# A change to a kernel

A Trainium2 kernel in raw Bass for eight cores. Each change is traced through the code before it is run; then its result is given, and at the end why.

## The inputs

From the reference program:

~~~python
D_MODEL = 1024
BATCH = 32
SEQ = 2048
DEPTH = 1
MIX_WIDTH = D_MODEL
POOL_WIDTH = MIX_WIDTH // 2
POOL_WINDOWS = (2, 4, 8, 16)
POOL_GROUPS = len(POOL_WINDOWS)
POOL_CH = POOL_WIDTH // POOL_GROUPS
SGU_WIDTH = MIX_WIDTH - POOL_WIDTH
SGU_HEADS = 4
SGU_HD = SGU_WIDTH // SGU_HEADS
CHUNK = 128
IN_COLS = POOL_WIDTH + 2 * SGU_WIDTH
D_FF = int(math.ceil((8 * D_MODEL / 3) / 256) * 256)
LN_EPS = 1e-5
DEEPNORM_ALPHA = float((2.0 * DEPTH) ** 0.25)
DEEPNORM_BETA = float((8.0 * DEPTH) ** -0.25)
kernel_name = "hybrid_pool_sgu_deepnorm_layer"
def setup_inputs(seed: int = 0) -> dict:
    key = jax.random.key(seed)
    ks = jax.random.split(key, 16)
    f32 = jnp.float32
    def nrm(k, shape, scale):
        return jax.random.normal(k, shape, f32) * scale
    return {
        "x": jax.random.normal(ks[0], (BATCH, SEQ, D_MODEL), f32),
        "w_in": nrm(ks[1], (DEPTH, D_MODEL, IN_COLS), D_MODEL ** -0.5),
        "pool_w": nrm(ks[2], (DEPTH, POOL_GROUPS, POOL_CH, POOL_CH), POOL_CH ** -0.5),
        "pool_scale": 1.0 + nrm(ks[3], (DEPTH, POOL_WIDTH), 0.1),
        "sgu_ln_g": 1.0 + nrm(ks[4], (DEPTH, SGU_WIDTH), 0.01),
        "sgu_ln_b": nrm(ks[5], (DEPTH, SGU_WIDTH), 0.01),
        "sgu_w": nrm(ks[6], (DEPTH, SGU_HEADS, CHUNK, CHUNK), CHUNK ** -0.5),
        "sgu_b": 1.0 + nrm(ks[7], (DEPTH, SGU_HEADS, CHUNK), 0.01),
        "w_out": nrm(ks[8], (DEPTH, MIX_WIDTH, D_MODEL), MIX_WIDTH ** -0.5 * DEEPNORM_BETA),
        "ln1_g": 1.0 + nrm(ks[9], (DEPTH, D_MODEL), 0.01),
        "ln1_b": nrm(ks[10], (DEPTH, D_MODEL), 0.01),
        "w_gate_up": nrm(ks[11], (DEPTH, D_MODEL, 2 * D_FF), D_MODEL ** -0.5),
        "w_down": nrm(ks[12], (DEPTH, D_FF, D_MODEL), D_FF ** -0.5 * DEEPNORM_BETA),
        "ln2_g": 1.0 + nrm(ks[13], (DEPTH, D_MODEL), 0.01),
        "ln2_b": nrm(ks[14], (DEPTH, D_MODEL), 0.01),
    }
~~~

## The kernel

This version passes the check below. Parts that the changes do not touch are left out, as marked.

~~~python
import numpy as np
from contextlib import ExitStack
import concourse.bass as bass
import concourse.mybir as mybir
from concourse.bass_utils import run_bass_kernel_spmd
F32 = mybir.dt.float32
F16 = mybir.dt.float16
AF = mybir.ActivationFunctionType
ALU = mybir.AluOpType
N_CORES = 8
D = 1024
SEQ = 2048
TOK = 4 * SEQ
T = 1024
NT = TOK // T
# ... lines 16 to 25 left out
    def up(self, event):
        self.value += self.step
        self.when[event] = self.value
        return self.sem, self.step
    def at(self, event):
        return self.sem, self.when.get(event, 1)
class Banks:
    def __init__(self, full, free):
        self.full, self.free, self.bank = full, free, {}
    def room(self, b):
        return self.free[b].sem, self.full[b].value
    def fill(self, b, event):
        self.bank[event] = b
        return self.full[b].up(event)
# ... lines 40 to 43 left out
    def emptied(self, event):
        b = self.bank.get(event, 0)
        return self.free[b].sem, self.full[b].at(event)[1]
# ... lines 47 to 49 left out
    def wait_ge(self, sem, value):
        if value > self.passed.get(id(sem), 0):
            self.passed[id(sem)] = value
            self.engine.wait_ge(sem, value)
class Rehearsal:
    def then_inc(self, sem, step):
        return self
    def wait_ge(self, sem, value):
        return self
# ... lines 59 to 62 left out
IN_SLOT = {0: 1, 1: 2, 4: 3, 5: 4, 2: 5, 3: 6}
OUT_SLOT = (4, 5, 6, 0)
PHASES = (0, 1, 4, 5, 3, 6, 2)
DN_BLOCK = {0: 0, 1: 1, 2: 2, 5: 3, 3: 4, 4: 5, 6: 6}
XB, YB = (5, 6, 7, 4), (0, 1, 2, 3)
PLAIN_BANKS = (5, 6, 7, 4, 0, 1, 2, 3)
PLAIN = tuple((dh, k0, min(k0 + 2, NH)) for dh in range(2) for k0 in range(0, NH, 2))
KPARTS = ((0, 4), (4, 8), (8, 11))
# ... lines 71 to 74 left out
A_HALF = NJ * 1024
# ... lines 76 to 90 left out
def build_nc():
# ... lines 92 to 95 left out
    xT_d = din("xT", [NT, 2, 128, 4096])
    w_in_d = din("w_in", [6, 128, 2048])
# ... lines 98 to 101 left out
    sbB_d = din("sgu_bB", [128, 512])
# ... lines 103 to 121 left out
    with ExitStack() as es:
        def sb(name, shape, dt):
            return es.enter_context(nc.sbuf_tensor("sb_" + name, list(shape), dt))
        aR = sb("a", [128, 2 * NJ * 512], F16)
        hT = sb("hT", [128, 7 * 2048], F16)
        H = sb("h", [128, 12, D], F32)
        M = sb("mix", [128, 8, T], F16)
        XS = sb("xs", [128, 8192], F16)
        ring = sb("ring", [128, 7 * 2048], F16)
        g1B = sb("g1B", [128, D], F32)
        b1B = sb("b1B", [128, D], F32)
        g2B = sb("g2B", [128, D], F32)
        b2B = sb("b2B", [128, D], F32)
        Bsg = sb("Bsg", [128, 4, 128], F32)
        wsT = sb("wsT", [128, 4, 128], F16)
        ident = sb("ident", [128, 128], F16)
        g1T = sb("g1T", [128, 8], F32)
        b1T = sb("b1T", [128, 8], F32)
        sgT = sb("sgT", [128, 4], F32)
        scaleT = sb("scaleT", [128, 4], F32)
        cw = sb("cw", [128, 4, 16], F32)
        halo = sb("halo", [128, 4, 16], F16)
        ylast = sb("ylast", [128, 4], F32)
        nhalf = sb("nhalf", [128, 8], F32)
        st = sb("st", [128, 24, 8], F32)
        stv = sb("stv", [128, 8, 12], F32)
        junk = sb("junk", [128, D], F16)
        ps = es.enter_context(nc.psum_tensor("ps", [128, 8, 512], F32))
# ... lines 150 to 153 left out
        def landed(name):
            return signal(name, 16)
        banks = Banks([signal(f"bank{b}_full") for b in range(8)], [signal(f"bank{b}_free") for b in range(8)])
        plain_used = signal("plain_weights_used")
        ring_in = [landed(f"ring{s}_loaded") for s in range(7)]
        ring_cast = [landed(f"ring{s}_cast") for s in range(7)]
# ... lines 160 to 165 stand in the diff
        const_in = {n: landed("const_" + n) for n in (
            "ident", "sgT", "scaleT", "cw", "g1T", "b1T", "sguw", "mask", "sb", "bs", "poolw", "outp", "outs",
            "g1B", "b1B", "g2B", "b2B")}
        in_out = [landed(f"win{c}_stored") for c in range(6)]
        wout_out = [landed(f"wout{q}_stored") for q in range(4)]
        prep_in = [landed(f"prep{i}_loaded") for i in range(2)]
        prep_out = [landed(f"prep{i}_stored") for i in range(2)]
# ... lines 173 to 178 left out
        v_pool = signal("dve_pooled")
# ... lines 180 to 182 left out
        v_sgu = signal("dve_gated")
# ... lines 184 to 193 left out
        def hv(region, byte_lo, n):
            return region[:, byte_lo // 2: byte_lo // 2 + n]
        xp = hv(aR, XP_O, 4 * XP_W).rearrange("p (g t) -> p g t", g=4)
        yv = fv(aR, Y_O, T)
        uv = hv(aR, U_O, 4 * T).rearrange("p (h t) -> p h t", h=4)
        zv = hv(aR, Z_O, 8 * 512).rearrange("p (b c) -> p b c", b=8)
        z16 = [hv(aR, i * 2048, D) for i in range(4)] + [hv(hT, 24576, D), hv(hT, 26624, D), hv(aR, A_HALF, D),
                                                        hv(aR, A_HALF + 2048, D)]
        Xh = [XS[:, h * 4096:(h + 1) * 4096].rearrange("p (k t) -> p k t", k=8) for h in range(2)]
        foldW = hv(hT, 20480, 4096).rearrange("p (d g c) -> p d g c", d=2, g=4)
        wsg = H[:, 8:10, :].rearrange("p a c -> p (a c)").bitcast(F16).rearrange("p (d h c) -> p d h c", d=2, h=4)
        woutp = H[:, 10:12, :].rearrange("p a c -> p (a c)").bitcast(F16)
        poolw16 = hv(hT, 9216, 512)
        def rw(s, lo=0, hi=2048):
            return ring[:, s * 2048 + lo: s * 2048 + hi]
        def blk(s, i, n=1):
            return ring[:, s * 3584 + i * 512: s * 3584 + (i + n) * 512]
        def hTv(n, k0=0, k1=4):
            return hT[:, HB[n] * 2048 + k0 * 512: HB[n] * 2048 + k1 * 512]
        def av(half, j):
            return hv(aR, half * A_HALF + j * 1024, 512)
        def gv(b):
            return fv(hT, 12288 + (b % 4) * 2048, 512)
# ... lines 217 to 219 left out
        def tensor(e):
            w = Waits(e)
            turn = [0]
            def next_bank():
                turn[0] += 1
# ... lines 225 to 248 stand in the diff
                                   start=k == 0, stop=k == 7, skip_group_check=True)
                ins.then_inc(*banks.fill(bank, (kind, mt, c, half)))
            def transposes(mt, half, n):
                k = TR_ORDER[n]
                bank = next_bank()
                w.wait_ge(*banks.room(bank))
                w.wait_ge(*const_in["ident"].at(0))
                w.wait_ge(*a_z.at((mt, half * 4 + 3)))
                pv = ps[:, bank, :].bitcast(F16)
# ... lines 258 to 264 stand in the diff
                w.wait_ge(*banks.room(bank))
                for h in range(4):
# ... lines 267 to 272 stand in the diff
                    for g in range(4):
                        bank = next_bank()
                        w.wait_ge(*banks.room(bank))
                        o = g * 1024 + dh * 512
                        e.matmul(ps[:, bank, :], lhsT=poolw16[:, g * 128:(g + 1) * 128], rhs=woutp[:, o:o + 512], start=True,
# ... lines 278 to 297 stand in the diff
                                transposes(prev, done // 8, done % 8)
                                done += 1
            def gate(mt, half, h, bank):
                w.wait_ge(*v_z.at((mt, half * 4 + 3)))
                w.wait_ge(*v_set.at("wsT"))
                w.wait_ge(*banks.room(bank))
                for q in range(4):
# ... lines 305 to 333 stand in the diff
                                      5: (3, "T1", j % 3, False), 7: (4, "T3", 3, True), 3: (6, "B22", j % 3, False),
                                      4: (5, "T4", 3, False)}[name]
                w.wait_ge(*banks.room(bank))
                if i in (0, 1, 5) or mt > 1:
# ... lines 338 to 340 left out
                if j == 0:
                    if of[0] == "B":
                        for k in range(4):
                            w.wait_ge(*banks.emptied(("tr", mt, int(of == "B22"), k + (0 if of == "B11" else 4))))
# ... lines 345 to 348 left out
                for k in range(4):
                    ins = e.matmul(ps[:, bank, :], lhsT=wv[:, k, :], rhs=h[:, k, :], start=first and k == 0, stop=k == 3,
                                   skip_group_check=True)
                ins.then_inc(*banks.fill(bank, ("gu", mt, j, name)))
            def gate_up_stage(mt, down):
                gated = 0
                for name, j in gu_order():
                    product(mt, name, j)
                    if name in (2, 3) and mt < LAST and gated < 8 and j + (name == 3) >= 3:
                        gate(mt + 1, gated // 4, gated % 4, 5 + gated % 3)
                        gated += 1
                    if j + (name not in (1, 2, 6)) == NJ:
                        next(down)
            def down_phase(mt, at):
                prod = PHASES[at]
                of = {0: (aR, A11), 1: (aR, A12), 4: (aR, A11), 5: (aR, A21), 3: (hT, E1), 6: (aR, A22), 2: (aR, A12)}[prod]
                fill = XB if at % 2 == 0 else YB
                first = at in (0, 1, 3)
                for k0, k1 in KPARTS if at == 0 else ((0, NH),):
                    for i in range(4):
                        bank = fill[i]
                        if k0 == 0:
                            w.wait_ge(*banks.room(bank))
                        if at == 0:
                            w.wait_ge(*v_gu.at(("a1", mt, k1 - 1)))
                        elif at == 1:
                            w.wait_ge(*v_gu.at(("a1", mt, NJ - 1)))
                        elif at == 5:
# ... lines 377 to 379 left out
                        for k in range(k0, k1):
                            if k % 4 == 0:
                                w.wait_ge(*ring_in[dn_slot(at * 3 + k // 4)].at(("dn", mt, at * 3 + k // 4)))
                            ins = e.matmul(ps[:, bank, :], lhsT=hv(of[0], of[1] + k * 1024 + i * 256, 128),
                                           rhs=rw(dn_slot(at * 3 + k // 4), (k % 4) * 512, (k % 4 + 1) * 512),
                                           start=first and k == 0, stop=k == NH - 1, skip_group_check=True)
                        if k1 == NH:
                            ins.then_inc(*banks.fill(bank, ("dn", mt, prod, i)))
# ... lines 388 to 391 left out
            def plain_down_stage():
                for g, (dh, k0, k1) in enumerate(PLAIN):
                    s = dn_slot(g)
                    n = k1 - k0
                    rv = rw(s, 0, n * 1024).rearrange("p (k b c) -> p k b c", k=n, b=2)
                    for b in range(8):
                        bank = PLAIN_BANKS[b]
                        if k0 == 0:
                            w.wait_ge(*banks.room(bank))
                        w.wait_ge(*ring_cast[s].at(("plain", g, n - 1)))
                        for k in range(k0, k1):
                            for x in range(2):
                                f = k + NH * (x if dh == 0 else 1 - x)
                                w.wait_ge(*v_gu.at((("a1", "a2")[b // 4], 0, f)))
                                ins = e.matmul(ps[:, bank, :], lhsT=hv(aR, (b // 4) * A_HALF + f * 1024 + (b % 4) * 256, 128),
                                               rhs=rv[:, k - k0, x, :], start=k == 0 and x == 0, stop=k == NH - 1 and x == 1,
                                               skip_group_check=True)
                        if k1 == NH:
                            ins.then_inc(*banks.fill(bank, ("dn", 0, dh, b)))
                        elif b == 7:
# ... lines 412 to 419 stand in the diff
                down = plain_down_stage() if mt == 0 else down_stage(mt)
                gate_up_stage(mt, down)
                for _ in down:
# ... lines 423 to 430 left out
        def scalar(e):
            w = Waits(e)
            def v_gelu(mt, b):
# ... lines 434 to 436 left out
                elif mt == 1:
                    w.wait_ge(*v_z.at((0, b + 4)))
                e.activation(out=gv(b), in_=ps[:, b, :], func=AF.Gelu).then_inc(*banks.empty(("v", mt, b)))
            def xp_copy(mt, g, half):
                key = ("xp", mt, g, half)
                w.wait_ge(*banks.filled(key))
                e.activation(out=xp[:, g, 16 + half * 512:528 + half * 512], in_=ps[:, banks.bank.get(key, 0), :],
                             func=AF.Copy).then_inc(*banks.empty(key))
            def u_gelu(mt, c, half):
                key = ("u", mt, c, half)
                w.wait_ge(*banks.filled(key))
                e.activation(out=uv[:, c, half * 512:half * 512 + 512], in_=ps[:, banks.bank.get(key, 0), :],
                             func=AF.Gelu).then_inc(*banks.empty(key))
            def transposed(mt, half, n):
                k = TR_ORDER[n]
                key = ("tr", mt, half, k)
                w.wait_ge(*banks.filled(key))
                w.wait_ge(*const_in["g1T"].at(0))
                w.wait_ge(*const_in["b1T"].at(0))
                to = ("B11", "T3")[half] if k < 4 else ("B21", "B22")[half]
                pv = ps[:, banks.bank.get(key, 0), :].bitcast(F16)
# ... lines 458 to 472 left out
            def folded():
                for dh in range(2):
                    for g in range(4):
                        key = ("fold", dh, g)
                        w.wait_ge(*banks.filled(key))
                        e.activation(out=foldW[:, dh, g, :], in_=ps[:, banks.bank.get(key, 0), :],
# ... lines 479 to 501 left out
            def gate_up_stage(mt):
                for name, j in gu_order():
# ... lines 504 to 508 left out
                    if name == 1:
                        w.wait_ge(*banks.filled(key))
                        e.activation(out=s1, in_=ps[:, bank, :], func=AF.Copy).then_inc(*banks.empty(key))
                    elif name == 2:
                        w.wait_ge(*banks.emptied(key))
# ... lines 514 to 516 left out
                    elif name == 6:
                        w.wait_ge(*banks.filled(key))
                        if j >= 2:
                            w.wait_ge(*banks.emptied(("gu", mt, j - 2, 4)))
                        e.activation(out=s2, in_=ps[:, bank, :], func=AF.Copy).then_inc(*banks.empty(key))
                    elif name == 5:
                        w.wait_ge(*banks.filled(key))
                        if j >= 2:
                            w.wait_ge(*banks.emptied(("gu", mt, j - 2, 7)))
                        e.activation(out=s4, in_=ps[:, bank, :], func=AF.Copy).then_inc(*banks.empty(key))
                    elif name == 3:
# ... lines 528 to 530 left out
                        e.activation(out=l2, in_=ps[:, bank, :], func=AF.Silu).then_inc(*banks.empty(key))
# ... lines 532 to 550 left out
        def vector(e):
            w = Waits(e)
            def setup():
                w.wait_ge(*const_in["sguw"].at(0))
                w.wait_ge(*const_in["mask"].at(0))
                e.tensor_tensor(out=wsT[:].rearrange("p h t -> p (h t)"), in0=fv(hT, 0, 512), in1=fv(hT, 2048, 512),
                                op=ALU.mult).then_inc(*v_set.up("wsT"))
                w.wait_ge(*const_in["poolw"].at(0))
                w.wait_ge(*const_in["scaleT"].at(0))
                for g in range(4):
                    e.tensor_scalar(out=poolw16[:, g * 128:(g + 1) * 128], in0=fv(hT, 7168, 512)[:, g * 128:(g + 1) * 128],
                                    scalar1=scaleT[:, g:g + 1], scalar2=1.0 / WINDOWS[g], op0=ALU.mult,
                                    op1=ALU.mult).then_inc(*v_set.up(("poolw", g)))
            def bias_table():
                w.wait_ge(*banks.filled(("bsg",)))
                w.wait_ge(*const_in["bs"].at(0))
                e.tensor_tensor(out=Bsg[:].rearrange("p h t -> p (h t)"), in0=ps[:, banks.bank.get(("bsg",), 0), :],
                                in1=fv(hT, 5120, 512), op=ALU.add).then_inc(*banks.empty(("bsg",)))
            def v_stats(mt, b):
                w.wait_ge(*banks.emptied(("v", mt, b)))
# ... lines 571 to 573 left out
            def v_normal(mt, b):
                w.wait_ge(*p_vrstd.at((mt, b // 2)))
                e.tensor_scalar(out=zv[:, b, :], in0=gv(b), scalar1=stv[:, b, 6:7], scalar2=stv[:, b, 9:10],
                                op0=ALU.subtract, op1=ALU.mult).then_inc(*v_z.up((mt, b)))
            def pooled(mt, g):
                width = WINDOWS[g]
                odd = mt % 2
                w.wait_ge(*banks.emptied(("xp", mt, g, 0)))
                w.wait_ge(*banks.emptied(("xp", mt, g, 1)))
                w.wait_ge(*p_halo.at(("pad", mt, g)))
                if odd:
                    w.wait_ge(*v_pool.at(("last", mt - 1, g)))
                if g:
                    w.wait_ge(*v_pool.at((mt, g - 1)))
                e.tensor_tensor_scan(out=yv, data0=xp[:, g, 16:1040], data1=xp[:, g, 16 - width:1040 - width],
                                     initial=ylast[:, g:g + 1] if odd else 0.0, op0=ALU.add,
                                     op1=ALU.subtract).then_inc(*v_pool.up(("scan", mt, g)))
                w.wait_ge(*v_pool.at(("scan", mt, g)))
                if not odd:
                    e.tensor_copy(out=ylast[:, g:g + 1], in_=yv[:, T - 1:T]).then_inc(*v_pool.up(("last", mt, g)))
                    w.wait_ge(*const_in["cw"].at(0))
                    e.tensor_tensor(out=yv[:, 0:16], in0=yv[:, 0:16], in1=cw[:, g, :],
                                    op=ALU.mult).then_inc(*v_pool.up(("start", mt, g)))
                    w.wait_ge(*v_pool.at(("start", mt, g)))
                e.scalar_tensor_tensor(out=M[:, g, :], in0=xp[:, g, 16:1040], scalar=-float(width), in1=yv, op0=ALU.mult,
                                       op1=ALU.add).then_inc(*v_pool.up((mt, g)))
            def token_sums(mt, a):
                for n, x, y in (("T1", "T3", "B11"), ("T2", "B22", "T1"), ("T3", "B22", "T3"), ("T4", "B21", "T2")):
                    if n == "T1":
                        for k in (a, a + 1, a + 4, a + 5):
                            w.wait_ge(*banks.emptied(("tr", mt, 0, k)))
                            w.wait_ge(*banks.emptied(("tr", mt, 1, k)))
                    elif n in ("T2", "T4"):
                        w.wait_ge(*v_tsum.at((mt, "T1" if n == "T2" else "T2", a)))
                    if n == "T4":
# ... lines 609 to 626 stand in the diff
            def residual(mt, b, dh, key, scale, total_row):
                hh = H[:, row_slot(mt, b), dh * 512:(dh + 1) * 512]
                accum = {} if total_row is None else {"accum_out": st[:, total_row, dh:dh + 1]}
                w.wait_ge(*banks.filled(key))
                e.scalar_tensor_tensor(out=hh, in0=hh, scalar=scale, in1=ps[:, banks.bank.get(key, 0), :], op0=ALU.mult,
                                       op1=ALU.add, **accum).then_inc(*banks.empty(key))
            def mean(of, mt, b, row, keys):
                for key in keys:
                    w.wait_ge(*banks.emptied(key))
                e.tensor_scalar(out=st[:, row, 2:3], in0=st[:, row, 0:1], scalar1=st[:, row, 1:2], scalar2=-1.0 / D,
                                op0=ALU.add, op1=ALU.mult).then_inc(*v_mean.up((of, mt, b)))
            def affine(of, mt, b):
# ... lines 639 to 641 left out
                w.wait_ge(*const_in["g1B" if of == 1 else "g2B"].at(0))
                w.wait_ge(*const_in["b1B" if of == 1 else "b2B"].at(0))
# ... lines 644 to 646 left out
                e.scalar_tensor_tensor(out=H[:, s, :], in0=H[:, s, :], scalar=st[:, row, 2:3], in1=gB[:], op0=ALU.add,
                                       op1=ALU.mult).then_inc(*v_aff.up(("half", of, mt, b)))
                yield
                w.wait_ge(*p_rstd.at((of, mt, b // 4)))
                w.wait_ge(*v_aff.at(("half", of, mt, b)))
# ... lines 652 to 656 left out
                    yield from affine(of, mt, b)
            def input_stage(mt, prev, spare):
                for b in range(8):
                    v_stats(mt, b)
# ... lines 661 to 676 stand in the diff
                    token_sums(prev, 0)
                    token_sums(prev, 2)
            def output_stage(mt, spare):
                for n in range(16):
                    dh, b = n // 4 % 2, n // 8 * 4 + n % 4
                    row = (mt % 2) * 8 + b
                    if dh == 0:
                        w.wait_ge(*rows_in[row_slot(mt, b)].at((mt, b)))
                    residual(mt, b, dh, ("out", mt, b, dh), ALPHA, row)
                    if dh == 1:
# ... lines 687 to 712 left out
            def gate_up_stage(mt, spare):
# ... lines 714 to 716 left out
                gates = 0
                for name, j in gu_order():
                    q = j % 2
                    s1, s2, s4 = fv(XS, S1O + q * 2048, 512), fv(XS, S2O + q * 2048, 512), fv(XS, S4O + q * 2048, 512)
                    l1, l2 = hv(XS, SL1O + q * 1024, 512), hv(XS, SL2O + q * 1024, 512)
                    a1, a2 = av(0, j), av(1, j)
                    key = ("gu", mt, j, name)
                    if name == 2:
                        w.wait_ge(*banks.filled(key))
                        w.wait_ge(*banks.emptied(("gu", mt, j, 1)))
                        e.tensor_tensor(out=s1, in0=ps[:, 4, :], in1=s1, op=ALU.add).then_inc(*banks.empty(key))
                    elif name == 7:
                        w.wait_ge(*banks.filled(key))
                        w.wait_ge(*banks.emptied(("gu", mt, j, 5)))
                        e.tensor_tensor(out=a2, in0=ps[:, 3, :], in1=s4, op=ALU.add).then_inc(*banks.empty(key))
                        if mt <= 1 and j + 2 < NJ:
                            weight_sums(mt, j + 2)
                        elif mt > 1 and (j < 2 or j >= 6):
                            next(spare, None)
                    elif name == 3:
                        w.wait_ge(*banks.emptied(key))
                        w.wait_ge(*banks.emptied(("gu", mt, j, 7)))
                        e.tensor_tensor(out=a2, in0=a2, in1=l2, op=ALU.mult).then_inc(*v_gu.up(("a2", mt, j)))
                    elif name == 4:
                        w.wait_ge(*banks.filled(key))
                        w.wait_ge(*banks.emptied(("gu", mt, j, 6)))
                        if j == 12 and mt < LAST and mt % 2:
                            w.wait_ge(*p_halo.at(("halo", mt + 1, 3)))
                        e.tensor_tensor(out=a1, in0=ps[:, 3, :], in1=s2, op=ALU.add).then_inc(*banks.empty(key))
                        w.wait_ge(*banks.emptied(key))
                        w.wait_ge(*a_gu.at(("l1", mt, j)))
                        e.tensor_tensor(out=a1, in0=a1, in1=l1, op=ALU.mult).then_inc(*v_gu.up(("a1", mt, j)))
                        if mt == 1 and j % 2 == 0:
                            down_sums(j // 2)
# ... lines 751 to 756 stand in the diff
                    pass
            def hidden_sum(mt, prod, out, in0, in1, op):
                for f0, f1 in KPARTS:
                    n = (f1 - f0) * 512
                    o = f0 * 1024
                    ins = e.tensor_tensor(out=hv(out[0], out[1] + o, n), in0=hv(in0[0], in0[1] + o, n),
                                          in1=hv(in1[0], in1[1] + o, n), op=op)
                    ins.then_inc(*v_asum.up((mt, prod) if f1 == NH else (mt, prod, f0)))
            def down_stage(mt):
# ... lines 766 to 769 left out
                hidden_sum(mt, 3, (hT, E1), (aR, A21), (aR, A22), ALU.add)
# ... lines 771 to 775 left out
                hidden_sum(mt, 4, (aR, A11), (hT, E1), (aR, A11), ALU.subtract)
                w.wait_ge(*v_asum.at((mt, 4)))
                for i in range(4):
                    w.wait_ge(*banks.emptied(("dn", mt, 0, i)))
# ... lines 780 to 785 left out
                for i in range(4):
                    w.wait_ge(*banks.emptied(("dn", mt, 5, i)))
                    residual(mt, 4 + i, 1, ("dn", mt, 3, i), 1.0, 20 + i)
                for i in range(4):
                    w.wait_ge(*banks.emptied(("dn", mt, 4, i)))
# ... lines 791 to 800 left out
            def plain_down_stage():
                for b in range(8):
                    w.wait_ge(*v_aff.at((1, 0, b)))
                for dh in range(2):
                    for b in range(8):
                        residual(0, b, dh, ("dn", 0, dh, b), ALPHA, 16 + b)
                for b in (4, 5, 6, 7, 0, 1, 2, 3):
                    mean(2, 0, b, 16 + b, [("dn", 0, 0, b), ("dn", 0, 1, b)])
                return affines(2, 0, (4, 5, 6, 7, 0, 1, 2, 3))
            def chain(first, second):
                yield from first
# ... lines 812 to 819 stand in the diff
                early = affines(2, mt - 1, range(4)) if mt > 1 else nothing
                gate_up_stage(mt, chain(early, affines(1, mt, range(8))))
                late = plain_down_stage() if mt == 0 else down_stage(mt)
                if mt < LAST:
# ... lines 824 to 834 left out
        def gpsimd(e):
# ... lines 836 to 861 left out
            def pad(mt, g):
# ... lines 863 to 866 left out
                else:
                    e.memset(xp[:, g, 0:16], 0.0).then_inc(*p_halo.up(("pad", mt, g)))
                    w.wait_ge(*banks.emptied(("xp", mt, g, 1)))
# ... lines 870 to 875 left out
            def load_x(mt, half):
                e.dma_start(out=XS[:, half * 4096:half * 4096 + 2048],
                            in_=xT_d[mt, half, :, 0:2048]).then_inc(*x_in[half * 2].up(mt))
                e.dma_start(out=XS[:, half * 4096 + 2048:half * 4096 + 4096],
# ... lines 880 to 885 stand in the diff
                    w.wait_ge(*banks.filled(("gu", 0, j - 4, 4)))
                    w.wait_ge(*gu_out[s][0].at((0, j - 4)))
                else:
# ... lines 889 to 893 left out
            def load_plain(g):
                dh, k0, k1 = PLAIN[g]
# ... lines 896 to 900 left out
                elif PLAIN[g - 7][2] == NH:
# ... lines 902 to 904 left out
                rv = rw(s, 0, (k1 - k0) * 1024).rearrange("p (k b c) -> p k b c", k=k1 - k0, b=2)
                for k in range(k0, k1):
                    e.dma_start(out=rv[:, k - k0, :, :],
                                in_=w_dn_d[k, :, 2 * dh:2 * dh + 2, :]).then_inc(*ring_cast[s].up(("plain", g, k - k0)))
            def load_prep(k):
                if k < 2:
                    for b in range(4):
                        w.wait_ge(*rows_out[b].at((0, b)))
                else:
# ... lines 914 to 933 stand in the diff
            w.wait_ge(*banks.filled(("u", 0, 3, 1)))
            load_x(1, 0)
            load_x(1, 1)
# ... lines 937 to 947 left out
            for mt in range(NT):
                if mt == 0:
                    for j in range(4, NJ):
                        load_gate_up(j)
                    for g in range(12):
                        load_plain(g)
                        if g == 6:
                            w.wait_ge(*v_gu.at(("a1", 0, NJ - 1)))
                            load_x(2, 0)
                            load_x(2, 1)
                elif mt + 2 < NT:
                    w.wait_ge(*v_gu.at(("a1", mt, NJ - 1)))
                    w.wait_ge(*banks.filled(("dn", mt, PHASES[2], 0)))
                    load_x(mt + 2, 0)
                    w.wait_ge(*banks.filled(("dn", mt, PHASES[4], 0)))
                    load_x(mt + 2, 1)
# ... lines 964 to 973 left out
        def sync(e):
            w = Waits(e)
            def const(name, dst, src):
                e.dma_start(out=dst, in_=src).then_inc(*const_in[name].up(0))
            def load_row(mt, b):
# ... lines 979 to 981 left out
                elif mt == 1 and b < 4:
# ... lines 983 to 985 left out
                elif mt == 2 and b < 4:
# ... lines 987 to 992 left out
            def store_row(mt, b):
                s = row_slot(mt, b)
                r0 = mt * T + b * 128
# ... lines 996 to 1002 stand in the diff
                if c in (0, 1, 4):
                    if mt == 2:
                        w.wait_ge(*banks.filled(("dn", 0, 1, 7)))
                    else:
                        w.wait_ge(*banks.filled(("dn", mt - 2, PHASES[6], 3)))
                else:
                    w.wait_ge(*banks.filled(("out", mt - 1, 7, 1 if c == 3 else 0)))
                w.wait_ge(*in_out[c].at(0))
                e.dma_start(out=rw(s), in_=scr_in[c]).then_inc(*ring_in[s].up(("in", mt, c)))
            def load_out(mt, q):
                s = OUT_SLOT[q]
# ... lines 1014 to 1021 left out
                e.dma_start(out=rw(s), in_=scr_out[q]).then_inc(*ring_in[s].up(("out", mt, q)))
            def load_down(mt, i):
                s = dn_slot(i)
                at, part = i // 3, i % 3
                k0, k1 = KPARTS[part]
# ... lines 1027 to 1034 left out
                if mt == 1:
                    for k in range(k0, k1):
                        w.wait_ge(*prep_out[k % 2].at(k))
                e.dma_start(out=rw(s, 0, (k1 - k0) * 512),
                            in_=scr_dn[DN_BLOCK[PHASES[at]], :, k0 * 512:k1 * 512]).then_inc(*ring_in[s].up(("dn", mt, i)))
            def gate_up_room(mt, j):
                if j >= 4:
                    w.wait_ge(*banks.filled(("gu", mt, j - 4, 4)))
                elif mt < LAST:
# ... lines 1044 to 1074 left out
                w.wait_ge(*v_wsum.at((1, j, 6)))
                e.dma_start(out=scr_gu[j, :, 3072:3584], in_=blk(s, 6)).then_inc(*gu_out[s][3].up((1, j)))
            def store_prep(k):
                for i in (4, 5, 3, 6):
# ... lines 1079 to 1085 stand in the diff
            const("sguw", fv(hT, 0, 512).rearrange("p (h t) -> p h t", h=4), sguwT_d)
            const("mask", fv(hT, 2048, 512).rearrange("p (h t) -> p h t", h=4), maskT_d)
            const("sgT", sgT[:], sgT_d)
            const("bs", fv(hT, 5120, 512).rearrange("p (h t) -> p h t", h=4), bsB_d)
# ... lines 1090 to 1095 left out
            for dh in range(2):
                for g in range(4):
                    w.wait_ge(*banks.emptied(("fold", dh, g)))
                e.dma_start(out=scr_out[dh * 2], in_=foldW[:, dh].rearrange("p g c -> p (g c)")).then_inc(*wout_out[dh * 2].up(0))
                w.wait_ge(*const_in["outs"].at(0))
                e.dma_start(out=scr_out[dh * 2 + 1], in_=wsg[:, dh].rearrange("p h c -> p (h c)")).then_inc(*wout_out[dh * 2 + 1].up(0))
# ... lines 1102 to 1106 left out
            for mt in range(NT):
# ... lines 1108 to 1127 left out
                elif 1 < mt < LAST:
# ... lines 1129 to 1135 left out
                if mt < LAST:
# ... lines 1137 to 1140 left out
                    if mt + 2 < NT:
                        load_in(mt + 2, 0)
                        load_in(mt + 2, 1)
# ... lines 1144 to 1147 left out
                    if mt + 2 < NT:
                        load_in(mt + 2, 4)
                        for c in (5, 2, 3):
                            load_in(mt + 2, c)
# ... lines 1152 to 1242 left out
~~~

## The check

Each version is built for the chip and then run in the instruction-level simulator with its race detector on. The run must end, and the outputs must be finite and agree with the reference within bounds. A version can fail by a data race, a semaphore race, a deadlock, NaN or inf, wrong values, a read of memory that it has not written, or a refusal by the build. The simulator fills memory that was never written with NaN and refuses most reads of bytes that still belong to an earlier tile. The race detector takes semaphore waits and drains, with what follows from them, as order. Queue order serves between TensorE's matmuls and transposes, except in the row-tile case below; on another engine it does not order a compute instruction's write after an earlier compute instruction's read, whatever the distance. It also counts as data races, when nothing orders them, two engines on one PSUM bank and 32-partition quadrant, reads included; two matmuls from different row tiles of one tiling mode into one bank and quadrant; and two Pool instructions in which different Q7 cores both read or both write the same 16 partitions, the cores being counted from each operand's start partition. A wait on an engine's compute instruction covers its earlier compute instructions. Most reads of SBUF or PSUM bytes last written under another tensor's name are refused, padding included.

## Change 1, to the kernel above

~~~diff
--- before.py
+++ after.py
@@ -160,6 +160,7 @@
         gu_cast = [[landed(f"gu{s}_cast{p}") for p in range(2)] for s in range(4)]
         gu_in = [[landed(f"gu{s}_loaded{p}") for p in range(2)] for s in range(4)]
         gu_out = [[landed(f"gu{s}_stored{p}") for p in range(4)] for s in range(4)]
+        first_in = [landed(f"first{k}_cast") for k in range(8)]
         x_in = [landed(f"x{i}_loaded") for i in range(4)]
         rows_in = [landed(f"row{s}_loaded") for s in range(12)]
         rows_out = [landed(f"row{s}_stored") for s in range(12)]
@@ -225,24 +226,33 @@
                 return (turn[0] - 1) % 8
             def weights_in(mt, c):
                 return (ring_cast if mt < 2 else ring_in)[IN_SLOT[c]].at(("in", 0 if mt == 1 else mt, c))
-            def v_block(mt, b, bank, k0=0, k1=8):
-                if k0 == 0:
-                    w.wait_ge(*banks.room(bank))
-                for k in range(k0, k1):
+            def v_product(mt, b, k):
+                return e.matmul(ps[:, b, :], lhsT=Xh[b // 4][:, k, (b % 4) * 128:(b % 4) * 128 + 128],
+                                rhs=rw(IN_SLOT[k // 4], (k % 4) * 512, (k % 4) * 512 + 512), start=k == 0, stop=k == 7,
+                                skip_group_check=True)
+            def v_block(mt, b):
+                w.wait_ge(*banks.room(b))
+                for k in range(8):
                     if k % 4 == 0:
-                        w.wait_ge(*weights_in(mt, k // 4))
+                        if mt > 1:
+                            w.wait_ge(*weights_in(mt, k // 4))
                         w.wait_ge(*x_in[(b // 4) * 2 + k // 4].at(mt))
-                    ins = e.matmul(ps[:, bank, :], lhsT=Xh[b // 4][:, k, (b % 4) * 128:(b % 4) * 128 + 128],
-                                   rhs=rw(IN_SLOT[k // 4], (k % 4) * 512, (k % 4) * 512 + 512), start=k == 0, stop=k == 7,
-                                   skip_group_check=True)
-                if k1 == 8:
-                    ins.then_inc(*banks.fill(bank, ("v", mt, b)))
+                    ins = v_product(mt, b, k)
+                ins.then_inc(*banks.fill(b, ("v", mt, b)))
+            def first_v():
+                for k in range(8):
+                    w.wait_ge(*first_in[k].at("x"))
+                    for b in range(8):
+                        ins = v_product(0, b, k)
+                        if k == 7:
+                            ins.then_inc(*banks.fill(b, ("v", 0, b)))
             def channels(mt, kind, c, half):
                 chunk = c // 2 + (4 if kind == "xp" else 2)
                 bank = next_bank()
                 w.wait_ge(*banks.room(bank))
                 w.wait_ge(*weights_in(mt, chunk))
-                w.wait_ge(*x_in[half * 2 + 1].at(mt))
+                if mt:
+                    w.wait_ge(*x_in[half * 2 + 1].at(mt))
                 wv = rw(IN_SLOT[chunk]).rearrange("p (k c) -> p k c", k=8)
                 for k in range(8):
                     ins = e.matmul(ps[:, bank, :], lhsT=wv[:, k, (c % 2) * 128:(c % 2) * 128 + 128], rhs=Xh[half][:, k, :],
@@ -258,7 +268,7 @@
                 for q in range(4):
                     ins = e.transpose(pv[:, q * 128:(q + 1) * 128], z16[half * 4 + q][:, k * 128:(k + 1) * 128], ident[:])
                 ins.then_inc(*banks.fill(bank, ("tr", mt, half, k)))
-            def setup():
+            def bias_products():
                 bank = next_bank()
                 w.wait_ge(*const_in["sb"].at(0))
                 w.wait_ge(*v_set.at("wsT"))
@@ -267,6 +277,7 @@
                     ins = e.matmul(ps[:, bank, h * 128:(h + 1) * 128], lhsT=hv(hT, 4096, 512)[:, h * 128:(h + 1) * 128],
                                    rhs=wsT[:, h, :], start=True, stop=True, skip_group_check=True)
                 ins.then_inc(*banks.fill(bank, ("bsg",)))
+            def fold_products():
                 w.wait_ge(*v_set.at(("poolw", 3)))
                 w.wait_ge(*const_in["outp"].at(0))
                 for dh in range(2):
@@ -278,20 +289,20 @@
                                  stop=True, skip_group_check=True).then_inc(*banks.fill(bank, ("fold", dh, g)))
             def input_stage(mt, prev):
                 if mt == 0:
-                    for k0 in (0, 4):
-                        for b in range(4):
-                            v_block(mt, b, b, k0, k0 + 4)
-                    for b in range(4, 8):
-                        v_block(mt, b, b)
+                    first_v()
                 else:
                     for b in range(8):
-                        v_block(mt, b, b)
+                        v_block(mt, b)
                 turn[0] = 0
                 done = 0
                 for n in range(16):
+                    if mt == 0 and n == 8:
+                        bias_products()
+                        for m in range(8):
+                            gate(0, m // 4, m % 4, next_bank())
                     channels(mt, "xp" if n < 8 else "u", n % 8 // 2, n % 2)
                     if mt == 0 and n == 11:
-                        setup()
+                        fold_products()
                     if prev is not None and n >= 3:
                         for _ in range(1 if n < 9 else 2):
                             if done < 16:
@@ -305,29 +316,42 @@
                     ins = e.matmul(ps[:, bank, q * 128:(q + 1) * 128], lhsT=zv[:, half * 4 + q, h * 128:(h + 1) * 128],
                                    rhs=wsT[:, h, :], start=True, stop=True, skip_group_check=True)
                 ins.then_inc(*banks.fill(bank, ("sg", mt, h, half)))
+            def output_chain(mt, b, dh, bank, ks):
+                if ks[0] == 0 or mt == 0 and ks[0] == 4:
+                    w.wait_ge(*banks.room(bank))
+                for k in ks:
+                    if mt == 0:
+                        wk = foldW[:, dh, k, :] if k < 4 else wsg[:, dh, k - 4, :]
+                    else:
+                        wk = rw(OUT_SLOT[dh * 2 + k // 4], (k % 4) * 512, (k % 4) * 512 + 512)
+                    ins = e.matmul(ps[:, bank, :], lhsT=M[:, k, b * 128:(b + 1) * 128], rhs=wk, start=k == (0 if mt else 4),
+                                   stop=k == (7 if mt else 3), skip_group_check=True)
+                if ks[-1] == (7 if mt else 3):
+                    ins.then_inc(*banks.fill(bank, ("out", mt, b, dh)))
+            def first_output_stage():
+                w.wait_ge(*const_in["outs"].at(0))
+                for half in range(2):
+                    chains = [(n, half * 4 + n % 4, n // 4) for n in range(8)]
+                    w.wait_ge(*v_sgu.at((0, 3, half)))
+                    for bank, b, dh in chains:
+                        output_chain(0, b, dh, bank, range(4, 8))
+                    w.wait_ge(*v_pool.at((0, 3)))
+                    for bank, b, dh in chains:
+                        for g in range(4):
+                            w.wait_ge(*banks.emptied(("fold", dh, g)))
+                        output_chain(0, b, dh, bank, range(4))
             def output_stage(mt):
+                if mt == 0:
+                    first_output_stage()
+                    return
                 turn[0] = 0
                 for n in range(16):
                     dh, b = n // 4 % 2, n // 8 * 4 + n % 4
-                    bank = next_bank()
-                    w.wait_ge(*banks.room(bank))
                     w.wait_ge(*v_sgu.at((mt, 3, b // 4)))
                     w.wait_ge(*v_pool.at((mt, 3)))
-                    if mt == 0:
-                        for g in range(4):
-                            w.wait_ge(*banks.emptied(("fold", dh, g)))
-                        w.wait_ge(*const_in["outs"].at(0))
-                    else:
-                        w.wait_ge(*ring_in[OUT_SLOT[dh * 2]].at(("out", mt, dh * 2)))
-                        w.wait_ge(*ring_in[OUT_SLOT[dh * 2 + 1]].at(("out", mt, dh * 2 + 1)))
-                    for k in range(8):
-                        if mt == 0:
-                            wk = foldW[:, dh, k, :] if k < 4 else wsg[:, dh, k - 4, :]
-                        else:
-                            wk = rw(OUT_SLOT[dh * 2 + k // 4], (k % 4) * 512, (k % 4) * 512 + 512)
-                        ins = e.matmul(ps[:, bank, :], lhsT=M[:, k, b * 128:(b + 1) * 128], rhs=wk, start=k == 0,
-                                       stop=k == 7, skip_group_check=True)
-                    ins.then_inc(*banks.fill(bank, ("out", mt, b, dh)))
+                    w.wait_ge(*ring_in[OUT_SLOT[dh * 2]].at(("out", mt, dh * 2)))
+                    w.wait_ge(*ring_in[OUT_SLOT[dh * 2 + 1]].at(("out", mt, dh * 2 + 1)))
+                    output_chain(mt, b, dh, next_bank(), range(8))
             def product(mt, name, j):
                 s = j % 4
                 i, of, bank, first = {1: (0, "B11", j % 3, True), 2: (1, "B21", 4, True), 6: (2, "T2", j % 3, False),
@@ -412,8 +436,6 @@
                             ins.then_inc(*plain_used.up(g))
                         yield
             input_stage(0, None)
-            for n in range(8):
-                gate(0, n // 4, n % 4, n % 8)
             output_stage(0)
             input_stage(1, 0)
             for mt in range(NT):
@@ -609,18 +631,19 @@
                         w.wait_ge(*banks.filled(("tr", mt, 1, 7)))
                     e.tensor_tensor(out=hTv(n, a, a + 2), in0=hTv(x, a, a + 2), in1=hTv(y, a, a + 2),
                                     op=ALU.subtract).then_inc(*v_tsum.up((mt, n, a)))
-            def gated(mt, h, half):
+            def mixed(mt, h, half):
                 key = ("sg", mt, h, half)
-                mv = M[:, 4 + h, half * 512:half * 512 + 512]
                 w.wait_ge(*banks.filled(key))
                 w.wait_ge(*const_in["sgT"].at(0))
                 if mt == 0:
                     w.wait_ge(*banks.emptied(("bsg",)))
-                e.scalar_tensor_tensor(out=mv.rearrange("p (q t) -> p q t", q=4),
+                e.scalar_tensor_tensor(out=M[:, 4 + h, half * 512:half * 512 + 512].rearrange("p (q t) -> p q t", q=4),
                                        in0=ps[:, banks.bank.get(key, 0), :].rearrange("p (q t) -> p q t", q=4),
                                        scalar=sgT[:, h:h + 1], in1=Bsg[:, h:h + 1, :].broadcast_to([128, 4, 128]),
                                        op0=ALU.mult, op1=ALU.add).then_inc(*banks.empty(key))
-                w.wait_ge(*banks.emptied(key))
+            def gated(mt, h, half):
+                mv = M[:, 4 + h, half * 512:half * 512 + 512]
+                w.wait_ge(*banks.emptied(("sg", mt, h, half)))
                 w.wait_ge(*banks.emptied(("u", mt, h, half)))
                 e.tensor_tensor(out=mv, in0=mv, in1=uv[:, h, half * 512:half * 512 + 512],
                                 op=ALU.mult).then_inc(*v_sgu.up((mt, h, half)))
@@ -661,16 +684,23 @@
                     if b % 2 == 1 and b > 1:
                         v_normal(mt, b - 3)
                         v_normal(mt, b - 2)
+                v_normal(mt, 6)
+                v_normal(mt, 7)
                 if mt == 0:
                     setup()
-                v_normal(mt, 6)
-                v_normal(mt, 7)
                 for g in range(4):
                     pooled(mt, g)
+                    if mt == 0 and g == 0:
+                        bias_table()
+                    if mt == 0 and g < 2:
+                        for h in range(4):
+                            mixed(0, h, g)
+                    elif mt == 0 and g == 2:
+                        for half in range(2):
+                            for h in range(4):
+                                gated(0, h, half)
                     for _ in range(2):
                         next(spare, None)
-                if mt == 0:
-                    bias_table()
                 for _ in spare:
                     pass
                 if prev is not None:
@@ -751,6 +781,7 @@
                         if j >= 6:
                             next(spare, None)
                     if name in (2, 3) and mt < LAST and gates < 8 and j + (name == 3) >= 3:
+                        mixed(mt + 1, gates % 4, gates // 4)
                         gated(mt + 1, gates % 4, gates // 4)
                         gates += 1
                 for _ in spare:
@@ -812,8 +843,6 @@
                 yield from second
             nothing = iter(())
             input_stage(0, None, nothing)
-            for n in range(8):
-                gated(0, n % 4, n // 4)
             output_stage(0, nothing)
             input_stage(1, 0, nothing)
             for mt in range(NT):
@@ -880,6 +909,11 @@
                             in_=xT_d[mt, half, :, 2048:4096]).then_inc(*x_in[half * 2 + 1].up(mt))
             def load_in(c):
                 e.dma_start(out=rw(IN_SLOT[c]), in_=w_in_d[c]).then_inc(*ring_cast[IN_SLOT[c]].up(("in", 0, c)))
+            def load_first(k):
+                e.dma_start(out=rw(IN_SLOT[k // 4], k % 4 * 512, k % 4 * 512 + 512),
+                            in_=w_in_d[k // 4, :, k % 4 * 512:k % 4 * 512 + 512]).then_inc(*first_in[k].up("w"))
+                e.dma_start(out=XS[:].rearrange("p (h c) -> p h c", h=2)[:, :, k * 512:k * 512 + 512],
+                            in_=xT_d[0, :, :, k * 512:k * 512 + 512].rearrange("h p c -> p h c")).then_inc(*first_in[k].up("x"))
             def load_gate_up(j):
                 s = j % 4
                 if j >= 4:
@@ -914,20 +948,21 @@
                     w.wait_ge(*prep_out[k % 2].at(k - 2))
                 e.dma_start(out=prep(k, 0, 4), in_=w_dn_d[k].rearrange("p b c -> p (b c)")).then_inc(*prep_in[k % 2].up(k))
             e.memset(nhalf[:], -0.5).then_inc(*p_set.up(0))
-            load_in(0)
-            e.dma_start(out=XS[:, 0:2048], in_=xT_d[0, 0, :, 0:2048]).then_inc(*x_in[0].up(0))
-            load_in(1)
-            e.dma_start(out=XS[:, 2048:4096], in_=xT_d[0, 0, :, 2048:4096]).then_inc(*x_in[1].up(0))
-            w.wait_ge(*ring_cast[IN_SLOT[0]].at(("in", 0, 0)))
-            load_x(0, 1)
+            for k in range(8):
+                if k > 2:
+                    w.wait_ge(*first_in[k - 3].at("x"))
+                load_first(k)
+            w.wait_ge(*first_in[5].at("x"))
             load_in(4)
-            w.wait_ge(*ring_cast[IN_SLOT[1]].at(("in", 0, 1)))
+            w.wait_ge(*first_in[6].at("x"))
             load_in(5)
-            w.wait_ge(*x_in[1].at(0))
+            w.wait_ge(*first_in[7].at("x"))
             load_in(2)
+            w.wait_ge(*ring_cast[IN_SLOT[4]].at(("in", 0, 4)))
+            e.dma_start(out=hv(hT, 4096, 512), in_=sbB_d).then_inc(*const_in["sb"].up(0))
+            load_in(3)
+            w.wait_ge(*ring_cast[IN_SLOT[5]].at(("in", 0, 5)))
             e.dma_start(out=woutp.rearrange("p (g c) -> p g c", g=4), in_=w_outp_d).then_inc(*const_in["outp"].up(0))
-            load_in(3)
-            e.dma_start(out=hv(hT, 4096, 512), in_=sbB_d).then_inc(*const_in["sb"].up(0))
             e.dma_start(out=wsg, in_=w_outs_d).then_inc(*const_in["outs"].up(0))
             e.dma_start(out=ident[:], in_=ident_d).then_inc(*const_in["ident"].up(0))
             stage_stats(0)
@@ -996,7 +1031,11 @@
                 w.wait_ge(*v_aff.at((2, mt, b)))
                 e.dma_start(out=out_d[r0:r0 + 128, :], in_=H[:, s, :]).then_inc(*rows_out[s].up((mt, b)))
             def store_in(c):
-                w.wait_ge(*ring_cast[IN_SLOT[c]].at(("in", 0, c)))
+                if c < 2:
+                    for k in range(c * 4, c * 4 + 4):
+                        w.wait_ge(*first_in[k].at("x"))
+                else:
+                    w.wait_ge(*ring_cast[IN_SLOT[c]].at(("in", 0, c)))
                 e.dma_start(out=scr_in[c], in_=rw(IN_SLOT[c])).then_inc(*in_out[c].up(0))
             def load_in(mt, c):
                 s = IN_SLOT[c]
@@ -1079,7 +1118,7 @@
                     w.wait_ge(*v_prep.at((k, i)))
                 e.dma_start(out=scr_dn[:, :, k * 512:(k + 1) * 512].rearrange("i p c -> p i c"),
                             in_=prep(k, 0, 7).rearrange("p (i c) -> p i c", i=7)).then_inc(*prep_out[k % 2].up(k))
-            w.wait_ge(*ring_cast[IN_SLOT[0]].at(("in", 0, 0)))
+            w.wait_ge(*first_in[6].at("x"))
             const("scaleT", scaleT[:], scaleT_d)
             const("poolw", fv(hT, 7168, 512).rearrange("p (g c) -> p g c", g=4), poolwT_d)
             const("cw", cw[:], cw_d)
~~~

### Trace

1. Hunks in diff order:
 - `first_in`: eight new DMA semaphores.
 - `v_block` is split into `v_product`, `v_block` and `first_v`. `channels` skips its `x_in` wait for mt 0.
 - `setup` on TensorE is split into `bias_products` and `fold_products`.
 - `input_stage(0)` calls `first_v`, then at n == 8 the bias and eight `gate` products, and at n == 11 the folds.
 - `output_chain` and `first_output_stage` start mt 0 with k = 4..7 and end with k = 0..3, in banks 0..7.
 - The later `gate(0,..)` loop is removed.
 - VectorE: `gated` is split into `mixed` and `gated`. `input_stage(0)` reorders `setup`, `bias_table`, `mixed` and `gated`. The gate-up stage calls both, and the old mt 0 loop is removed.
 - Pool: `load_first` fills ring slots 1, 2 and XS, and the other loads are reordered.
 - Sync: `store_in` and the constants wait on `first_in`.

2. Semaphores. Printed ones: 16 bank, 1 plain, 14 ring, 32 gu, 4 x, 24 rows, 17 const, 6 + 4 + 4 stores and prep, 8 new: 130. The engine signals in the gaps are few lines, so the count stays below the 256 on the core, of which some are reserved.

3. Can a wait on `first_in[k]` be met by the wrong increments? `up("w")` makes 16 and `up("x")` makes 32. Every printed wait uses `at("x")` = 32, the sum of both DMAs. The Trainium skill warns that two DMAs in flight on one semaphore make intermediate values meaningless. No wait here uses 16, and each semaphore takes these two DMAs only. Only the full sum passes.

4. Addresses. k = 0: weight columns 0..512 of slot 1, XS columns 0..512 and 4096..4608. k = 5: slot `IN_SLOT[1]` = 2, columns 512..1024, XS 2560..3072 and 6656..7168. k = 7: slot 2 columns 1536..2048, XS 3584..4096 and 7680..8192. `v_product` reads `rw(IN_SLOT[k // 4], (k % 4) * 512, ...)` and `Xh[b // 4][:, k, ...]`, the same bytes. The destination takes its partitions from dim 0, and the queue is still Pool, where a cast is legal. All bytes are written before the wait on 32.

5. Events no longer raised: `x_in` for mt 0, and `ring_cast[1]`, `ring_cast[2]` for ("in", 0, 0/1). Readers: `channels` is guarded by `if mt`; `v_block` asks `weights_in` only for mt > 1; at mt 1 TensorE has itself passed all `first_in`. `store_in(0)` and `store_in(1)` wait on four `first_in` each. `channels` uses chunks 2..5, whose `load_in` stays. The default of `at` is 1, and counts come from `up`, so later values shift together. The printed lines leave no reader of a dead event.

6. `first_v` has no `room` wait. Each of banks 0..7 is filled for the first time; k = 0 starts each bank, k = 7 stops and signals ("v", 0, b). The accumulation groups are in eight different banks, so no `start` clears another. Later users wait `room`, value 1, on the GELU's emptying.

7. Banks in `input_stage(0)`. xp n = 0..7 takes 0..7. bsg takes 0; gates m = 0..6 take 1..7, m = 7 takes 0; u n = 8..11 takes 1..4; folds take 5, 6, 7, 0, 1, 2, 3, 4; u n = 12..15 takes 5, 6, 7, 0. Before, bsg took 4 and the folds the same eight, so the ScalarE order (u to n = 11, folds, the rest) still fits: folds into 1..4 need u n = 8..11 emptied, and u n = 12 needs the first fold emptied.

8. Is there a cycle TensorE–VectorE? `bias_products` needs wsT; `setup` follows `v_normal(0, 7)`, which of TensorE's work needs only the v products. `gate` m = 7 needs bsg emptied; `bias_table` comes after `pooled(0, 0)`, which needs xp copies and a pad. u n = 8..11 needs the sg of half 0, emptied by `mixed(0, h, 0)` after g = 0. Folds in 5, 6, 7, 0 need half 1, `mixed(0, h, 1)` after g = 1. `gated` at g = 2 needs u(3, 1), which needs the folds; these need nothing of `gated`. The chain is acyclic among these two and ScalarE.

9. Pool in that chain. `pooled(0, g)` waits `p_halo.at(("pad", 0, g))`, and now u products depend on `pooled(0, 0)` and `pooled(0, 1)`. Pool waits for ("u", 0, 3, 1) before `load_x(1, 0)`. If `pad(0, 0)` were issued after that wait, the loop would close. `stage_stats(0)` stands before it; its body and lines 937 to 947 are left out, so where the pad is called is not visible. In the pad itself the printed wait is on xp only. The printed lines show no cycle; this is the dependency that stays open.

10. Other Pool waits: `first_in[k - 3]`, then 5, 6, 7, then ring slots 4 and 5. They wait only on DMAs already issued, before `stage_stats(0)`. "outp" and "sb" changed place, and their readers wait on `const_in`.

11. VectorE split. `mixed` writes M rows 4 + h and signals the bank's free semaphore; `gated` waits `banks.emptied(("sg", ...))` before its in-place multiply, so read-after-write has a semaphore. `mixed` reads Bsg after the wait on ("bsg",). `in0` is PSUM, `in1` SBUF: one PSUM tensor input, legal. The gate-up stage calls both in a row, the former sequence. The order of `v_sgu` increments stays half 0, h 0..3, half 1.

12. `first_output_stage`. Half 0: bank n, b = n % 4, dh = n // 4; `room` then k = 4..7 with start at 4. Second pass: `ks[0] == 0` asks `room` again, but the full value has not risen because `fill` comes only at `ks[-1] == 3`, so the wait is already passed. k = 0..3 accumulates, stop at 3, then `fill`. Half 1 refills bank n after the residual. VectorE takes ("out", 0, b, dh) in the same order. `v_sgu`, `v_pool`, fold and "outs" waits all precede the reads.

13. Overlays. `z16[4]` at hT byte 24576 lies on foldW's dh = 1 part (24576 to 28672). Would a normalisation of row 4 overtake a chain of row 7? The printed affine waits on `p_rstd.at((of, mt, b // 4))`, per four rows, and the means behind it need all eight chains. The ScalarE wait is left out, but chain order and fill order match the old ones. `z16[0..3]` follow `v_pool(0, 3)` through the out products. XS for mt 1 is loaded after u(0, 3, 1), the last reader. wsg's last reader is still in the last chains of half 1.

14. mt > 0: `output_chain(mt, b, dh, next_bank(), range(8))` waits room, starts at 0, stops at 7, fills. The arithmetic is that of before.

15. Weighing. No printed line gives a race, a missing write or a wrong operand. The riskiest new dependency is the u products on `pooled(0, 0)`; the bank order and the scan's waits on xp alone close it on the printed engines, with the Pool pad's place unseen. The forecast is a pass, with a deadlock as the leading alternative.

Verdict before the run: it passes the check (chance of passing: 72 in 100).

### Result

The version passed the check. It also gave the right result on a Trainium2 chip.

## Why change 1 passed

A near version failed with a semaphore race:

~~~text
SemaphoreRace: Pool (I-22806) waits for semaphore $163 first0_cast >= 16, which can be met by Pool (I-22800) (incremented it to 16) and also by Pool (I-22801) (incremented it to 32): on hardware the wait may pass after either.
~~~

From that version to this one:

~~~diff
--- before.py
+++ after.py
@@ -242,5 +242,4 @@
             def first_v():
                 for k in range(8):
-                    w.wait_ge(*first_in[k].at("w"))
                     w.wait_ge(*first_in[k].at("x"))
                     for b in range(8):
@@ -952,5 +951,4 @@
             for k in range(8):
                 if k > 2:
-                    w.wait_ge(*first_in[k - 3].at("w"))
                     w.wait_ge(*first_in[k - 3].at("x"))
                 load_first(k)
@@ -1036,5 +1034,4 @@
                 if c < 2:
                     for k in range(c * 4, c * 4 + 4):
-                        w.wait_ge(*first_in[k].at("w"))
                         w.wait_ge(*first_in[k].at("x"))
                 else:
~~~

The easiest place to break was `first_in[k]`, because `load_first(k)` starts two DMAs on that one semaphore: the weight piece, `.then_inc(*first_in[k].up("w"))`, then the x piece, `.then_inc(*first_in[k].up("x"))`. Each adds 16, so "w" stands for 16 and "x" for 32. Nothing orders the two completions.

The near version also waited for `first_in[k].at("w")`, in `first_v`, before `load_first` on Pool, and in `store_in`. The message names the Pool wait on `first0_cast` >= 16, which either DMA's increment can meet: 16 does not say that the weights landed. In the near version a wait for 32 followed each of these, so the data was still covered; the checker refused the ambiguous wait itself.

In this version every printed wait on `first_in` uses `at("x")`, 32, the sum of all increments the semaphore ever receives. Only both DMAs together reach it, so it covers both pieces, in either order of landing. The rule comes from the message, and the Trainium skill's DMA page agrees: with two DMAs in flight on one semaphore, early completions of one can fill the other's count.

The version also gave the right result on the chip.

The trace in hindsight. The forecast was right. Step 3 decided it: both DMAs on `first_in[k]`, 16 and 32, and "No wait here uses 16", which is exactly what separates this version from the near one. Step 15 nevertheless names the u products' dependence on `pooled(0, 0)` as the riskiest place and leaves the semaphore out.

Two steps slip in a detail, neither with an effect on the forecast. Step 10 has Pool wait on "ring slots 4 and 5": the waits are on `ring_cast[IN_SLOT[4]]` and `ring_cast[IN_SLOT[5]]`, which are slots 3 and 4, holding chunks 4 and 5. Step 2's list adds up to 130, but it leaves out the printed engine signals `v_pool` and `v_sgu`, so the printed semaphores are 132. Recounted and found right: the addresses of step 4, and the banks of step 7, which give bsg bank 0 and folds 5, 6, 7, 0, 1, 2, 3, 4.

Steps 5, 9 and 13 touch left-out lines. The pass settles step 9's doubt about the place of `pad` under Pool's wait for ("u", 0, 3, 1): no deadlock arose.

To carry over. When a change puts two unordered DMAs on one semaphore, check that every wait on it asks for the sum of both increments; a wait for the first count alone can be met by either DMA.
